# A change to a kernel

A Trainium2 kernel in raw Bass. Each change is traced through the code before it is run; then its result is given, and at the end why.

## The inputs

From the reference program:

~~~python
D_MODEL = 1024
BATCH = 1
SEQ = 512
DEPTH = 2
DEC_BATCH = 8
DEC_SEQ = 1
PAST_LEN = 1024
PAGE_SIZE = 128
N_A_LAYERS = DEPTH // 2
N_B_LAYERS = DEPTH - N_A_LAYERS
A_HEADS = 8
A_DK = D_MODEL // A_HEADS
A_DV = D_MODEL // A_HEADS
CONV_W = 4
CHUNK = 64
A_QKV = 2 * A_HEADS * A_DK + A_HEADS * A_DV
A_IN = A_QKV + A_HEADS * A_DV + 2 * A_HEADS
B_HEADS = 16
B_KV_HEADS = 4
B_HD = D_MODEL // B_HEADS
B_GROUP = B_HEADS // B_KV_HEADS
WINDOW = 128
BLOCK = 128
ROT_DIM = B_HD // 4
ROPE_THETA = 500000.0
D_FF = 2816
N_EXPERTS = 8
TOP_K = 2
D_FF_EXPERT = 1024
N_DENSE = (DEPTH + 1) // 2
N_MOE = DEPTH // 2
EPS = 1e-6
kernel_name = "yoco_gdn_swa_sink_moe_step"
~~~

The reference program's inputs, by name, type and shape:

~~~text
x_prompt: float32 [1, 512, 1024]
x_sample: float32 [8, 1, 1024]
state_conv: float32 [1, 8, 3, 3072]
state_delta: float32 [1, 8, 8, 128, 128]
cache_k_win: float32 [8, 128, 4, 64]
cache_v_win: float32 [8, 128, 4, 64]
a_norm: float32 [1, 1024]
a_w_in: float32 [1, 1024, 4112]
a_conv_w: float32 [1, 4, 3072]
a_A_log: float32 [1, 8]
a_dt_bias: float32 [1, 8]
a_o_norm: float32 [1, 128]
a_w_out: float32 [1, 1024, 1024]
kv_norm: float32 [1024]
w_kv: float32 [1024, 512]
k_norm: float32 [64]
b_norm: float32 [1, 1024]
b_w_q: float32 [1, 1024, 1024]
b_q_norm: float32 [1, 64]
b_sinks: float32 [1, 16]
b_w_o: float32 [1, 1024, 1024]
ffn_norm: float32 [2, 1024]
dense_w_gu: float32 [1, 1024, 5632]
dense_w_down: float32 [1, 2816, 1024]
moe_router: float32 [1, 1024, 8]
moe_router_b: float32 [1, 8]
moe_w_gu: float32 [1, 8, 1024, 2048]
moe_w_down: float32 [1, 8, 1024, 1024]
~~~

## The kernel

This version passes the check below. Parts that the changes do not touch are left out, as marked.

~~~python
from contextlib import ExitStack
import numpy as np
import concourse.bass as bass
from concourse import mybir
F32 = mybir.dt.float32
F32R = mybir.dt.float32r
I32 = mybir.dt.int32
ALU = mybir.AluOpType
ACT = mybir.ActivationFunctionType
AX = mybir.AxisListType.X
ds = bass.ds
D = 1024
KT = D // 128
TP, TS = 512, 8
NT = TP + TS
HALF = NT // 2
AH, DK = 8, 128
NQKV = 3 * AH
# ... lines 19 to 22 left out
NE, FE = 8, 1024
SLOTS = 160
# ... lines 25 to 27 left out
ROUNDS = -(-NT // SLOTS)
BH, BKV, HD = 16, 4, 64
WIN = 128
PAST = 1024
EPS = 1e-6
NEG = -1e30
CHUNK = 2048
CI, CONE, CU, CHALFEYE = (128 * i for i in range(4))
# ... lines 36 to 43 left out
CEXP = CNEW + 8
# ... lines 45 to 55 left out
VA, VKV, VB, VF, VO, VK, VQ = 0, 8, 16, 24, 40, 41, 42
NVEC = 43
# ... lines 58 to 64 left out
    at = i % 64
# ... lines 66 to 112 left out
    def __init__(self, eng, sem, base=0):
        self.eng, self.sem, self.base, self.k = eng, sem, base, 0
    def link(self, ins):
        self.k += 1
        ins.then_inc(self.sem, 1)
        self.eng.wait_ge(self.sem, self.base + self.k)
# ... lines 119 to 122 left out
def split_buffers(nc, ctx, name):
    return [ctx.enter_context(nc.sbuf_tensor(f"{name}_{part}", [128, KT, NT], F32R)) for part in ("hi", "lo")]
def placed(nc, name, shape, dt, at):
    return nc.alloc_sbuf_tensor_at(name, shape, dt, offset=at)
def shared_buffers(nc, ctx):
    c = Core()
    c.base = {}
    def sb(name, shape, dt=F32):
        c.base[name] = -(-nc.sbuf_base // 32) * 32
        return ctx.enter_context(nc.sbuf_tensor(name, shape, dt))
    c.sem = lambda name: nc.alloc_semaphore(name=name)
    c.cst = sb("cst", [128, NEARLY])
    c.vec = sb("vec", [128, NVEC])
    c.h = sb("h", [128, KT, NT])
    c.w_raw = sb("w_raw", [128, 2, CHUNK])
    c.w_hi = sb("w_hi", [128, 2, CHUNK], F32R)
    c.w_lo = sb("w_lo", [128, 2, CHUNK], F32R)
    c.scratch = sb("scratch", [128, 2, NT])
    c.pair = sb("pair", [128, 2, NT])
    c.P = ctx.enter_context(nc.psum_tensor("P", [128, 8, 512], F32))
    c.raw_loaded = [c.sem("raw_loaded0"), c.sem("raw_loaded1")]
    c.hi_done = c.sem("hi_done")
    c.lo_done = c.sem("lo_done")
    return c
def cols(c, at, n=128):
    return c.cst[:, at:at + n] if at < NEARLY else c.late[:, at - NEARLY:at - NEARLY + n]
def slot(c, s):
    return c.P[:, 2 * s:2 * s + 2, 0:HALF]
def halves(ap):
    return ap.rearrange("p (b t) -> p b t", b=2)
def load_chunk(c, sp, number, s, src, wait=True):
# ... lines 154 to 159 left out
    else:
        dst = c.w_raw[:, s, 0:k_tiles * width].rearrange("p (k f) -> p k f", k=k_tiles)
        half = k_tiles // 2
        parts = [(dst[:, 0:half], src[:, 0:half]), (dst[:, half:], src[:, half:])]
    for to, of in parts:
# ... lines 165 to 168 left out
def three_products(nc, out, w_hi, w_lo, x_hi, x_lo, first, last):
    for n, (w, x) in enumerate(((w_hi, x_hi), (w_hi, x_lo), (w_lo, x_hi))):
        for b in range(2):
            ins = nc.tensor.matmul(out[:, b], w, x[:, b * HALF:(b + 1) * HALF],
                                   start=(first and n == 0), stop=(last and n == 2))
    return ins
class Stream:
    def __init__(self, base, n, src):
        assert base % 2 == 0 and n % 2 == 0
        self.base, self.n, self.src = base, n, src
        self.end = base + n
    def number(self, i, j):
        return i * 2 + (self.base + j)
    def start(self, c, sp, wait=True):
# ... lines 183 to 186 left out
    def rest(self, c, sp):
        with sp.Fori(1, self.n // 2) as i:
            for j in range(2):
                load_chunk(c, sp, self.number(i, j), j, self.src(i, j))
    def split_hi(self, nc, c, act, i, j):
        act.wait_ge(c.raw_loaded[j % 2], i * 32 + 32 * ((self.base + j) // 2 + 1))
        nc.scalar.activation(c.w_hi[:, j % 2], c.w_raw[:, j % 2], ACT.Copy).then_inc(c.hi_done, 1)
    def split_lo(self, nc, c, dve, i, j):
        dve.wait_ge(c.hi_done, self.number(i, j) + 1)
        nc.vector.tensor_tensor(c.w_lo[:, j % 2], c.w_raw[:, j % 2], c.w_hi[:, j % 2].bitcast(F32),
                                ALU.subtract).then_inc(c.lo_done, 1)
# ... lines 198 to 207 left out
class Handover:
    def __init__(self, c, name, gain, x, rstd, late):
        self.gain, self.late = gain, late
        self.x_hi, self.x_lo = x
        self.rstd, self.total = rstd, c.scratch[:, 0]
        self.hi_ready, self.lo_ready, self.squared, self.added, self.summed, self.mean_ready, self.root_ready, self.rstd_ready = (
            c.sem(f"{name}_{s}") for s in ("x_hi", "x_lo", "squared", "squares_added", "summed", "mean", "root", "rstd"))
    def factor(self, c, k):
        return c.vec[:, self.gain + k:self.gain + k + 1]
    def high(self, nc, c, act, k):
        nc.scalar.activation(self.x_hi[:, k], c.h[:, k], ACT.Copy, scale=self.factor(c, k)).then_inc(self.hi_ready, 1)
    def low(self, nc, c, dve, k):
        dve.wait_ge(self.hi_ready, k + 1)
        nc.vector.scalar_tensor_tensor(self.x_lo[:, k], c.h[:, k], self.factor(c, k), self.x_hi[:, k].bitcast(F32),
                                       ALU.mult, ALU.subtract).then_inc(self.lo_ready, 1)
    def square(self, nc, c, act, k):
        if k >= 2:
            act.wait_ge(self.added, k - 1)
        nc.scalar.activation(c.pair[:, k % 2], c.h[:, k], ACT.Square).then_inc(self.squared, 1)
    def gather(self, nc, c, pool, k):
        pool.wait_ge(self.squared, k + 1)
        if k == 0:
            nc.gpsimd.tensor_copy(self.total, c.pair[:, 0]).then_inc(self.added, 1)
        else:
            pool.wait_ge(self.added, k)
            nc.gpsimd.tensor_tensor(self.total, self.total, c.pair[:, k % 2], ALU.add).then_inc(self.added, 1)
    def wait_tile(self, c, pe, k):
        pe.wait_ge(self.lo_ready, k + 1)
    def sum_up(self, c, pe, s):
        pe.wait_ge(self.added, KT)
        for b in range(2):
            ins = pe.matmul(slot(c, s)[:, b], cols(c, CONE), self.total[:, b * HALF:(b + 1) * HALF], start=True, stop=True)
        ins.then_inc(self.summed, 1)
    def root(self, nc, act):
        act.wait_ge(self.mean_ready, 1)
        nc.scalar.activation(self.rstd, self.rstd, ACT.Sqrt).then_inc(self.root_ready, 1)
    def finish(self, nc, c, dve, s):
        dve.wait_ge(self.summed, 1)
        nc.vector.tensor_scalar(halves(self.rstd), slot(c, s), 1.0 / D, EPS, ALU.mult, ALU.add).then_inc(self.mean_ready, 1)
# ... lines 247 to 312 stand in the diff
            parts = [(VA, 8, as_rows(io["a_norm"][0])), (VKV, 8, as_rows(io["kv_norm"])),
                     (VB, 8, as_rows(io["b_norm"][0])), (VF, 8, as_rows(io["ffn_norm"][0])),
                     (VF + 8, 8, as_rows(io["ffn_norm"][1])), (VO, 1, io["a_o_norm"])]
# ... lines 316 to 419 stand in the diff
                nc.scalar.activation(L.edge[:, t], u[:, TP:TP + 11], ACT.Copy)
                nc.scalar.activation(L.y[:, t % 3], u[:, 3:3 + NT], ACT.Copy,
                                     scale=L.conv_w[:, 3 * NQKV + t:3 * NQKV + t + 1]).then_inc(y_started, 1)
# ... lines 423 to 430 stand in the diff
                if t % 2:
                    split((t + 3) // 2)
# ... lines 433 to 438 stand in the diff
            act.wait_ge(own_a, 1)
# ... lines 440 to 455 stand in the diff
            def take(t):
                dve.wait_ge(ready, t + 1)
                if t >= 3:
                    dve.wait_ge(convolved, min(t - 2, NQKV))
                if t >= NQKV + 3:
                    dve.wait_ge(z_done, t - NQKV - 2)
# ... lines 462 to 468 stand in the diff
                    ins = nc.vector.scalar_tensor_tensor(y[:, 0:TP], u[:, tap:tap + TP],
                                                         L.conv_w[:, tap * NQKV + t:tap * NQKV + t + 1], y[:, 0:TP], ALU.mult, ALU.add)
# ... lines 471 to 485 stand in the diff
                take(t)
                if t:
                    convolve(t - 1)
                if t % 2:
                    split((t + 3) // 2)
                if t == 1:
# ... lines 492 to 497 stand in the diff
            for t in range(NQKV + 1, 2 * st.n):
                take(t)
                if t % 2:
                    split((t + 3) // 2)
                if t == NQKV + 3:
                    dve.wait_ge(act_step, 3)
                    step.link(nc.vector.scalar_tensor_tensor(t3, t1, 0.0, t2, ALU.max, ALU.add))
                    step.link(nc.vector.tensor_scalar(gb[0:AH, :], t3, L.a_rate[:], -1.0, ALU.mult, ALU.mult))
                    for part, row in ((0, 0), (1, 32)):
                        step.link(nc.vector.tensor_tensor(
                            L.gate_spread[:, part * 64:part * 64 + 64].rearrange("p (h b) -> p h b", b=TS),
                            gb[:, TP:NT].unsqueeze(1).broadcast_to([128, AH, TS]),
                            cols(c, CI + row, AH).unsqueeze(2).broadcast_to([128, AH, TS]), ALU.mult))
def narrow_product(nc, pe, out, w_hi, w_lo, c):
    for k in range(KT):
        ins = three_products(nc, out, w_hi[:, k], w_lo[:, k], c.x_hi[:, k], c.x_lo[:, k], k == 0, k == KT - 1)
    return ins
def head_norm_phase(nc, c, name, tiles, width, rows_buf, mean=True, split=False, picks=None):
    sem = lambda s: c.sem(f"{name}_{s}")
    squared, summed, root, inverse, spread, scaled = (sem(s) for s in
        ("squared", "summed", "root", "inverse", "spread", "scaled"))
    gated, hi_ready = (sem("gated"), sem("hi_ready")) if split else (None, None)
    n, per = len(tiles), 128 // width
    R = n * per
    rows, inv = rows_buf[0:R, 0], rows_buf[0:R, 1]
    def to_rows(t):
        at = (CTALL if per == 1 else CTWIN) + MAXR - per * t
        return cols(c, at, R)
    with nc.Block() as block:
        @block.scalar
        def _(act):
            for t in range(n):
                if t >= 2:
                    act.wait_ge(summed, t - 1)
                nc.scalar.activation(c.pair[:, t % 2], tiles[t][0], ACT.Square).then_inc(squared, 1)
            act.wait_ge(summed, n)
            nc.scalar.activation(halves(rows), slot(c, 0)[0:R], ACT.Sqrt, scale=1.0 / width if mean else 1.0,
                                 bias=c.cst[0:R, CEPS:CEPS + 1]).then_inc(root, 1)
            if split:
                for t in range(n):
                    act.wait_ge(gated, t + 1)
                    nc.scalar.activation(c.x_hi[:, t], tiles[t][0], ACT.Copy).then_inc(hi_ready, 1)
        @block.tensor
        def _(pe):
            for t in range(n):
                pe.wait_ge(squared, t + 1)
# ... lines 544 to 547 left out
            pe.wait_ge(inverse, 1)
# ... lines 549 to 578 left out
HL = AH // 2
# ... lines 580 to 583 left out
        self.at = {who: 0 for who in steps}
# ... lines 585 to 593 left out
def delta_phase(nc, c, io, L, sp_next):
    by_level = lambda *names: [f"{name}{s}" for s in LEVELS for name in names]
    prep, inv, chain = ([Lane(c, f"{what}{g}", steps) for g in range(2)] for what, steps in (
        ("prep", {"pe": ["decay", "k_tok", "kk", "qk", "v_tok", "ssq"],
                  "act": ["e_last", "e_left", "e_tok", "e_row", "k_copy", "e_attn", "sq_k", "root"],
                  "dve": ["left", "diff", "LT", "c", "attn", "VP", "q_dec", "bq"],
                  "pool": ["sq_q", "mask", "LT"]}),
        ("inv", {"pe": ["E1"] + by_level("Y", "XW") + ["Y64", "W64"],
# ... lines 602 to 608 left out
    sem = lambda s: c.sem(f"delta_{s}")
    own, cleared, levelled, stored = (sem(s) for s in ("own", "cleared", "levelled", "stored"))
    edge_turned, edge_read, edge_stored = (sem(f"edge_{s}") for s in ("turned", "read", "stored"))
# ... lines 612 to 615 left out
    L.s_stored, L.stored = s_stored, stored
    gates_pe, gates_dve = sem("gates_pe"), sem("gates_dve")
    ident, ones = cols(c, CI), cols(c, CONE)
    both = (0, 1)
    bank = lambda g, b: c.P[:, 4 * g + b].rearrange("p (h x) -> p h x", h=HL)
    half = lambda g, b, i: c.P[:, 4 * g + b, 256 * i:256 * i + 256].rearrange("p (h x) -> p h x", h=HL)
# ... lines 622 to 636 left out
    Z = L.over_raw
# ... lines 638 to 642 left out
    k_row, v_row, q_mem, junk = (Z[:, 256 * i:256 * i + 256].rearrange("p (k d) -> p k d", k=2) for i in range(4))
# ... lines 644 to 647 left out
    col = lambda i: L.s_col[:, 2 * i:2 * i + 2]
# ... lines 649 to 651 left out
    with nc.Block() as block:
# ... lines 653 to 672 left out
        def _(pool):
            low = pool.to_reg(NEG)
# ... lines 675 to 770 left out
        def _(pe):
            def turn(to, of):
                for h in range(HL):
                    ins = pe.transpose(to[:, h], of[:, h], ident)
                return ins
# ... lines 776 to 1018 left out
        def _(act):
            def copy(to, of, **more):
                return nc.scalar.activation(to, of, ACT.Copy, **more)
# ... lines 1022 to 1355 left out
class Split:
    def __init__(self, c, src):
        self.src, self.hi_ready, self.low_ready = src, c.sem("split_hi_ready"), c.sem("split_low_ready")
    def high(self, nc, c, act, tiles):
        for k in tiles:
            nc.scalar.activation(c.x_hi[:, k], self.src[:, k], ACT.Copy).then_inc(self.hi_ready, 1)
    def wait_tile(self, c, pe, k):
        pe.wait_ge(self.low_ready, k + 1)
    def low(self, nc, c, dve, tiles):
        for k in tiles:
            dve.wait_ge(self.hi_ready, k + 1)
            nc.vector.tensor_tensor(c.x_lo[:, k], self.src[:, k], c.x_hi[:, k].bitcast(F32), ALU.subtract).then_inc(self.low_ready, 1)
def add_to_residual_phase(nc, c, name, st, sp_first, sp_next, split, onward, nxt):
    ready, evacuated, hi_half, lo_half = (c.sem(f"{name}_{s}") for s in ("ready", "evacuated", "first_hi_half", "first_lo_half"))
# ... lines 1370 to 1372 left out
        def _(sp):
            sp_first(sp)
            st.rest(c, sp)
            sp_next(sp)
# ... lines 1377 to 1435 left out
        def _(pool):
            for k in range(KT):
                if k not in onward.late:
                    onward.gather(nc, c, pool, k)
def gate_up_tensor(nc, c, pe, number, at, ready, gate_read, up_read, j, norm=None):
# ... lines 1441 to 1454 left out
    ready, gate_read, up_read, silu_done, f_made, f_hi_ready, f_ready, down_ready, added, late = sems
    rstd = halves(inward.rstd)
# ... lines 1457 to 1459 left out
        def _(sp):
            st_gu.rest(c, sp)
            st_down.start(c, sp)
            st_down.rest(c, sp)
            sp.wait_ge(f_ready, NFF)
            sp.dma_start(c.late[:], io["constants"][:, NEARLY:NCST]).then_inc(late, 16)
            sp_next(sp)
            sp.wait_ge(late, 16)
        @block.gpsimd
        def _(pool):
            for k in inward.late:
                inward.gather(nc, c, pool, k)
            for k in range(KT):
                if k not in onward.late:
                    onward.gather(nc, c, pool, k)
# ... lines 1475 to 1576 left out
        self.hi_done, self.lo_done, self.used = c.sem("moe_hi_done"), c.sem("moe_lo_done"), c.sem("moe_used")
# ... lines 1578 to 1584 left out
        self.at = {what: m for m, what in enumerate(order)}
# ... lines 1586 to 1589 left out
        half = slice(0, FE) if kind == "gate" else slice(FE, 2 * FE)
# ... lines 1591 to 1595 left out
    def split_hi(self, nc, act, r, m):
        s = m % len(self.raw)
        act.wait_ge(self.loaded[s], r * (16 * self.n // len(self.raw)) + 16 * (m // len(self.raw) + 1))
        act.wait_ge(self.used, r * self.n + (m + 3))
        nc.scalar.activation(self.hi[m % 6], self.raw[s], ACT.Copy).then_inc(self.hi_done, 1)
    def split_lo(self, nc, dve, r, m):
        dve.wait_ge(self.hi_done, r * self.n + (m + 1))
        dve.wait_ge(self.used, r * self.n + (m + 3))
        nc.vector.tensor_tensor(self.lo[m % 6], self.raw[m % len(self.raw)], self.hi[m % 6].bitcast(F32),
                                ALU.subtract).then_inc(self.lo_done, 1)
# ... lines 1606 to 1610 left out
def out_and_expert_phase(nc, c, io, L, st, xs, ys):
    sem = lambda s: c.sem(f"moe_{s}")
# ... lines 1613 to 1625 left out
    NB = NCH + 1
# ... lines 1627 to 1634 left out
    x_hi = c.x_hi[:].rearrange("p k t -> p (k t)")
# ... lines 1636 to 1638 left out
    x_lo = c.x_lo[:].rearrange("p k t -> p (k t)").bitcast(F32)
# ... lines 1640 to 1649 left out
    ident = cols(c, CI)
    n_tiles = KT
    lg, one, two, cand, tmp, chosen, past, comb, slots, kept, rel = (L.r_work[:, i] for i in range(11))
    m1, m2, g1, g2, rstd, lo_slot, hi_slot, g_lo, g_hi = (L.r_stat[:, i] for i in range(9))
# ... lines 1654 to 1658 left out
    with nc.Block() as block:
        @block.sync
        def _(sp):
            st.rest(c, sp)
            bound = sp.alloc_register("sp_rounds")
            with sp.Fori(0, bound) as r:
                sp.sem_inc(round_open, 1)
                def store_y(e):
# ... lines 1667 to 1672 left out
                    base = r * (NE * SLOTS) + e * SLOTS
# ... lines 1674 to 1733 left out
        def _(pe):
# ... lines 1735 to 1772 left out
            with pe.Fori(0, bound) as r:
                def index(e, bank, at):
                    pe.wait_ge(picked, r * NE + (e + 1))
                    for first, many, col in ((0, BASE, at), (BASE, OVER, at + 1)):
                        for n, rows in blocks:
                            ins = pe.matmul(c.P[0:many, bank, col:col + 1], L.pick[0:rows, e % 2, n, first:first + many],
                                            cols(c, CTOK + n, 1)[0:rows], start=(n == 0), stop=(n == NCH))
                    ins.then_inc(indexed, 1)
# ... lines 1781 to 1796 left out
                def products(kind, e, p, bank, over, at, hi, lo, extra):
                    pair = (2 * p, 2 * p + 1)
                    def base(used):
                        for t in pair:
                            m = w.at[kind, e, t]
                            w_hi, w_lo = w.hi[m % 6], w.lo[m % 6]
# ... lines 1803 to 1948 left out
        def _(dve):
# ... lines 1950 to 1984 left out
            number = cols(c, CEXP, NE).unsqueeze(1).broadcast_to([128, NB, NE])
# ... lines 1986 to 2130 left out
def project_phase(nc, c, inward, other, st_kv, st_q, sp_next, kv, q):
    ready, evacuated = c.sem("kvq_ready"), c.sem("kvq_evacuated")
# ... lines 2133 to 2137 left out
        def _(sp):
            st_q.start(c, sp)
            st_q.rest(c, sp)
            sp_next(sp)
        @block.gpsimd
        def _(pool):
            for k in inward.late:
                inward.gather(nc, c, pool, k)
# ... lines 2146 to 2164 left out
        def _(act):
            for k in inward.late:
                inward.high(nc, c, act, k)
                inward.square(nc, c, act, k)
            for l in range(n - 1):
                if l:
                    act.wait_ge(ready, 2 * l)
                st, at = streams[l + 1]
                st.split_hi(nc, c, act, 0, at)
                if l == 0:
                    for k in range(KT):
                        other.high(nc, c, act, k)
                    inward.root(nc, act)
        @block.vector
        def _(dve):
            dve.sem_inc(evacuated, 4)
            for k in inward.late:
                inward.low(nc, c, dve, k)
            for l in range(n):
                if l + 1 < n:
                    st, at = streams[l + 1]
                    st.split_lo(nc, c, dve, 0, at)
                if l == 0:
                    for k in range(KT):
                        other.low(nc, c, dve, k)
                    inward.finish(nc, c, dve, 2)
                for t in (2 * l, 2 * l + 1):
                    dve.wait_ge(ready, t + 1)
                    nc.vector.tensor_tensor(halves(out(t)), slot(c, t % 4), halves(inward.rstd), ALU.mult).then_inc(evacuated, 1)
def rotary_phase(nc, c, L):
    sem = lambda s: c.sem(f"rotary_{s}")
    turned, own, done = sem("turned"), sem("own"), sem("done")
# ... lines 2197 to 2200 left out
        def _(pe):
            def product(s, w, x):
                for b in range(2):
                    ins = pe.matmul(slot(c, s)[:, b], w, x[:, b * HALF:(b + 1) * HALF], start=True, stop=True)
                return ins
            for t in range(n_q):
                if t >= 2:
                    pe.wait_ge(done, t - 1)
                product(t % 2, cols(c, CROT), L.q[:, t]).then_inc(turned, 1)
            for kv in range(BKV):
                pe.wait_ge(done, n_q + kv)
                x = L.kv[:, kv // 2]
                product(0, cols(c, CRD0 if kv % 2 == 0 else CRD1), x).then_inc(turned, 1)
                product(1, cols(c, CD0 if kv % 2 == 0 else CD1), x).then_inc(turned, 1)
# ... lines 2215 to 2229 left out
def window_phase(nc, c, io, L):
    sem = lambda s: c.sem(f"window_{s}")
    turned, read, stored = sem("turned"), sem("read"), sem("stored")
    row = lambda ap: ap.rearrange("t h d -> t (h d)")
    with nc.Block() as block:
# ... lines 2235 to 2250 left out
        def _(pe):
            ident = cols(c, CI)
# ... lines 2253 to 2282 left out
def attend_phase(nc, c, L):
    sem = lambda s: c.sem(f"attend_{s}")
    scored, shifted, weighed, divided, turned, placed, summed, out_hi, out_lo, own = (sem(s) for s in
        ("scored", "shifted", "weighed", "divided", "turned", "placed", "summed", "out_hi", "out_lo", "own"))
    N = NCH * BKV
    at = lambda i: (i // BKV, i % BKV)
# ... lines 2289 to 2299 left out
    square = lambda ap: ap.rearrange("p (u t) -> p u t", u=2)
    out = lambda i: c.P[:, 6 + i % 2, 0:256].rearrange("p (t q) -> p t q", t=2)
    with nc.Block() as block:
        @block.tensor
        def _(pe):
# ... lines 2305 to 2313 left out
            def turn(i):
                pe.wait_ge(divided, i + 1)
                if i >= 1:
                    pe.wait_ge(placed, i)
                for g in range(GQ):
                    for k in range(keys(i) // 128):
                        ins = pe.transpose(turned_probs[:, 2 * g + k], probs(i)[:, g, k * 128:(k + 1) * 128], cols(c, CI))
                ins.then_inc(turned, 1)
# ... lines 2322 to 2343 left out
        def _(dve):
# ... lines 2345 to 2357 left out
            def low(i):
                blk, kv = at(i)
                dve.wait_ge(out_hi, i + 1)
                x = (slice(None), slice(2 * kv, 2 * kv + 2), slice(blk * 128, blk * 128 + 128))
                nc.vector.tensor_tensor(c.x_lo[x], out(i), c.x_hi[x].bitcast(F32), ALU.subtract).then_inc(out_lo, 1)
# ... lines 2363 to 2405 left out
def sample_attend_phase(nc, c, L):
    sem = lambda s: c.sem(f"one_{s}")
    pe_step, act_step, own = sem("pe_step"), sem("act_step"), sem("own")
    ident = cols(c, CI)
    qz, kT, sT, sT2, p, st = L.qz, L.k_turned, L.scores_t, L.scores_t2, L.one_probs, L.one_stat
# ... lines 2411 to 2504 left out
def decoder_step(nc, io):
    k_p_n = lambda w: w.rearrange("(k p) n -> p k n", p=128)
    wide = lambda w: (lambda i, j: k_p_n(w)[:, :, ds(i * 512 + j * 256, 256)])
    s_in = Stream(0, (NQKV * 128 + D) // 256, wide(io["a_w_in"][0]))
# ... lines 2509 to 2517 left out
    ys = nc.dram_tensor("expert_out", [ROUNDS * NE * SLOTS, D], F32).ap()
    with ExitStack() as whole:
        c = shared_buffers(nc, whole)
        before = nc.snapshot_sems()
        L = Layer()
        def alloc(ctx, tag="", **shapes):
            return [ctx.enter_context(nc.sbuf_tensor(name + tag, shape, F32R if name.endswith(("_hi", "_lo")) else F32))
                    for name, shape in shapes.items()]
        nothing = lambda sp: None
        with ExitStack() as layer_a:
            start = -(-nc.sbuf_base // 32) * 32
            (L.a_log, L.dt_bias, L.a_rate, L.edge, L.g_tok, L.b_tok, L.G_tok, L.gb_sample, L.levels) = alloc(
                 layer_a, a_log=[AH, 1], dt_bias=[AH, 1], a_rate=[AH, 1], edge=[128, NQKV, 11],
                 g_tok=[128, NCH, AH], b_tok=[128, NCH, AH], G_tok=[128, NCH, AH], gb_sample=[128, 2 * AH * TS],
                 levels=[128, 6, 64])
            def based(name, shape):
                c.base[name] = -(-nc.sbuf_base // 32) * 32
                return layer_a.enter_context(nc.sbuf_tensor(name, shape, F32))
# ... lines 2536 to 2543 left out
            ab_at = gate_at - 3 * KT * 64 * 4
            L.ab_raw, L.ab_hi, L.ab_lo = (placed(nc, name, [128, KT, 64], dt, ab_at + i * KT * 64 * 4)
                                          for i, (name, dt) in enumerate((("ab_raw", F32), ("ab_hi", F32R), ("ab_lo", F32R))))
            L.gate_rows = placed(nc, "gate_rows", [128, NT], F32, gate_at)
            L.gate_spread = placed(nc, "gate_spread", [128, 128], F32, gate_at + 4 * NT)
            L.state_term = placed(nc, "state_term", [128, NQKV, TS], F32, gate_at + 4 * NT + 512)
            L.zeros = placed(nc, "zeros", [128, D], F32, c.base["delta_front"])
            L.token_sums = placed(nc, "token_sums", [128, 5], F32, c.base["z"])
            at = c.base["qkv"]
            L.x_tokens = placed(nc, "x_tokens", [128, 5, D], F32, at)
            L.vector_rows = placed(nc, "vector_rows", [128, 128], F32, at + 20 * D)
            L.conv_rows = placed(nc, "conv_rows", [128, 128], F32, at + 20 * D + 512)
# ... lines 2556 to 2567 stand in the diff
                names = ("ssk", "e_left", "e_last", "e_tok", "c", "c2", "bq", "so")
                L.small_at = {name: HL * i for i, name in enumerate(names)}
                at = c.base["conv_state"]
                L.small = [placed(nc, f"delta_small{g}", [128, 2, HL * len(names)], F32, at + 256 * g) for g in range(2)]
                L.s_decay = placed(nc, "s_decay", [128, AH * TS], F32, at + 512)
                L.s_col = placed(nc, "s_col", [128, 14], F32, at + 768)
                L.over_raw = placed(nc, "over_raw", [128, 2 * CHUNK], F32, c.base["w_raw"])
                assert -(-nc.sbuf_base // 32) * 32 == own_at
                [own] = alloc(ctx, delta_own=[128, 13, 512])
                over = [placed(nc, f"over_{w}", [128, n, 512], F32, c.base[w])
                        for w, n in (("w_hi", 8), ("w_lo", 8), ("scratch", 2), ("pair", 2))]
                pieces = [b[:, i] for b, n in zip([front, own] + over, (2, 13, 8, 8, 2, 2)) for i in range(n)]
# ... lines 2580 to 2616 left out
            def before_dense(sp):
                s_gu.start(c, sp)
                sp.wait_ge(L.s_stored, 16 * AH)
# ... lines 2620 to 2622 left out
        L.router, L.r_bias = alloc(whole, router=[128, KT, NE], r_bias=[128, NE])
# ... lines 2624 to 2638 left out
        with ExitStack() as ctx:
# ... lines 2640 to 2674 left out
            L.index = ctx.enter_context(nc.sbuf_tensor("index", [128, 2 * NE], I32))
# ... lines 2676 to 2686 left out
def kernel(**inputs):
# ... lines 2688 to 2691 left out
    arrays, io = {}, {}
    given = {**inputs, **constants()}
    for name in _INS:
        a = _np.ascontiguousarray(given[name])
        arrays[f"in_{name}_dram"] = a
        io[name] = nc.dram_tensor(f"in_{name}_dram", a.shape, F32, kind="ExternalInput").ap()
    for i, (name, shape) in enumerate(_OUTS):
        io[name] = nc.dram_tensor(f"out_{i}_dram", shape, F32, kind="ExternalOutput").ap()
# ... lines 2700 to 2702 left out
~~~

## The check

Each version is built for the chip and then run in the instruction-level simulator with its race detector on. The run must end, and the outputs must be finite and agree with the reference within bounds. A version can fail by a data race, a semaphore race, a deadlock, NaN or inf, wrong values, a read of memory that it has not written, or a refusal by the build. The simulator fills memory that was never written with NaN and refuses most reads of bytes that still belong to an earlier tile. The race detector takes semaphore waits and drains, with what follows from them, as order. Queue order serves between TensorE's matmuls and transposes, except in the row-tile case below; on another engine it does not order a compute instruction's write after an earlier compute instruction's read, whatever the distance. It also counts as data races, when nothing orders them, two engines on one PSUM bank and 32-partition quadrant, reads included; two matmuls from different row tiles of one tiling mode into one bank and quadrant; and two Pool instructions in which different Q7 cores both read or both write the same 16 partitions, the cores being counted from each operand's start partition. A wait on an engine's compute instruction covers its earlier compute instructions. Most reads of SBUF or PSUM bytes last written under another tensor's name are refused, padding included.

## Change 1, to the kernel above

~~~diff
--- before.py
+++ after.py
@@ -247,66 +247,116 @@
         dve.wait_ge(self.root_ready, 1)
         nc.vector.reciprocal(self.rstd, self.rstd).then_inc(self.rstd_ready, 1)
         dve.wait_ge(self.rstd_ready, 1)
-def load_phase(nc, c, io, L, st):
-    xt, rows, crow, srow, junk = L.x_tokens, L.vector_rows, L.conv_rows, L.state_rows, L.square_junk
-    in_c, in_v, in_s = c.sem("in_constants"), c.sem("in_vectors"), c.sem("in_state")
+def load_and_project_phase(nc, c, io, inward, st, L, ys):
+    xt, rows, crow, srow, junk, r = L.x_tokens, L.vector_rows, L.conv_rows, L.state_rows, L.square_junk, L.token_sums
+    in_c, in_s, in_w = c.sem("in_constants"), c.sem("in_state"), c.sem("in_conv_weights")
+    in_v, in_h = c.sem("in_gains"), c.sem("in_head_rows")
     in_x = [c.sem(f"in_tokens{t}") for t in range(5)]
-    turned, by_act, by_dve, other, taken = (c.sem(f"load_{s}") for s in ("turned", "by_act", "by_dve", "other", "taken"))
+    turned, small_turned, small_read, by_act, by_dve = (c.sem(f"load_{s}") for s in
+        ("turned", "small_turned", "small_read", "by_act", "by_dve"))
     cleared, squared, mean, root, inverse = (c.sem(f"load_{s}") for s in ("cleared", "squared", "mean", "root", "inverse"))
-    ab_cleared, L.ab_loaded = c.sem("gate_cleared"), c.sem("gate_loaded")
-    on_act = (1, 3, 5)
-    on_dve = (0, 2, 4, 6, 7)
+    state_turned, state_read, spread, spread_read, hi_half, lo_half = (c.sem(f"load_{s}") for s in
+        ("state_turned", "state_read", "spread", "spread_read", "hi_half", "lo_half"))
+    ab_cleared, ab_loaded = c.sem("gate_cleared"), c.sem("gate_loaded")
+    sem = lambda s: c.sem(f"in_{s}")
+    ready, evacuated, y_started, convolved, silu_done, z_done, own = (sem(s) for s in
+        ("ready", "evacuated", "y_started", "convolved", "silu_done", "z_done", "own"))
+    zeros, zeroed = sem("zeros"), sem("zeroed")
+    ab_hi_ready, ab_lo_ready, ab_ready, ab_taken, own_a, act_step, dve_step = (c.sem(f"gate_{s}") for s in
+        ("hi_ready", "lo_ready", "ready", "taken", "own_scalar", "act_step", "dve_step"))
+    gb, rstd = L.gate_rows, L.rstd_in
+    ab = c.pair[0:40, 0]
+    t1, t2, t3 = c.pair[0:AH, 0], c.pair[0:AH, 1], c.scratch[0:AH, 0]
     ident = cols(c, CI)
-    r = L.token_sums
+    on_act = (1, 3, 5, 7)
+    half = [(slice(None), 0, slice(i * CHUNK // 2, (i + 1) * CHUNK // 2)) for i in range(2)]
     with nc.Block() as block:
         @block.gpsimd
         def _(pool):
             nc.gpsimd.memset(r[:], 0.0).then_inc(cleared, 1)
             nc.gpsimd.memset(L.ab_raw[:], 0.0).then_inc(ab_cleared, 1)
             nc.gpsimd.memset(L.gate_rows[:], 0.0)
+            nc.gpsimd.memset(L.zeros[:], 0.0).then_inc(zeros, 1)
+            pool.wait_ge(zeros, 1)
+            for i in range(ROUNDS * NE * SLOTS // 128):
+                pool.wait_ge(convolved, i // 2 + 1)
+                pool.dma_start(ys[i * 128:(i + 1) * 128], L.zeros[:]).then_inc(zeroed, 16)
+            pool.wait_ge(zeroed, ROUNDS * NE * SLOTS // 8)
         @block.sync
         def _(sp):
             sp.dma_start(c.cst[:], io["constants"][:, 0:NEARLY]).then_inc(in_c, 16)
+            sp.dma_start(xt[0:TS, 4], io["x_sample"].rearrange("b s d -> (b s) d")).then_inc(in_x[4], 16)
             for t in range(4):
                 sp.dma_start(xt[:, t], io["x_prompt"][0, t * 128:(t + 1) * 128]).then_inc(in_x[t], 16)
-            sp.dma_start(xt[0:TS, 4], io["x_sample"].rearrange("b s d -> (b s) d")).then_inc(in_x[4], 16)
             st.start(c, sp, wait=False)
             w_in = io["a_w_in"][0].rearrange("(k p) n -> p k n", p=128)
             sp.wait_ge(ab_cleared, 1)
             for at, col in ((0, NQKV * 128 + D), (32, NQKV * 128 + D + AH)):
-                sp.dma_start(L.ab_raw[:, :, at:at + AH], w_in[:, :, col:col + AH]).then_inc(L.ab_loaded, 16)
+                sp.dma_start(L.ab_raw[:, :, at:at + AH], w_in[:, :, col:col + AH]).then_inc(ab_loaded, 16)
+            st.rest(c, sp)
         @block.tensor
         def _(pe):
-            pe.wait_ge(in_c, 16)
-            for t in range(4):
+            def turn(t):
                 pe.wait_ge(in_x[t], 16)
                 for k in range(KT):
+                    if (t, k) in ((0, 7), (2, 6), (3, 5)):
+                        pe.wait_ge(small_read, max(t, 1))
                     ins = pe.transpose(c.P[:, k, t * 128:(t + 1) * 128], xt[:, t, k * 128:(k + 1) * 128], ident)
                     if t == 3:
                         ins.then_inc(turned, 1)
+            pe.wait_ge(in_c, 16)
             pe.wait_ge(in_x[4], 16)
-            pe.wait_ge(by_dve, 1)
             for k in range(KT):
-                ins = pe.transpose(c.P[:, 0, k * TS:(k + 1) * TS], xt[0:TS, 4, k * 128:(k + 1) * 128], ident[0:TS, 0:TS])
-            ins.then_inc(other, 1)
-            pe.wait_ge(in_v, 16 * 13)
-            pe.wait_ge(by_act, 1)
-            pe.transpose(c.P[:, 1, 0:NVEC], rows[0:NVEC, :], ident[0:NVEC, 0:NVEC]).then_inc(other, 1)
-            pe.wait_ge(by_dve, 2)
-            pe.transpose(c.P[:, 2, 0:96], crow[0:96, :], ident[0:96, 0:96]).then_inc(other, 1)
-            pe.wait_ge(in_s, 16)
-            pe.wait_ge(by_act, 3)
-            pe.wait_ge(by_dve, 3)
-            for m in range(NQKV):
-                ins = pe.transpose(c.P[:, 3 + m // AH, (m % AH) * 24:(m % AH) * 24 + 24],
-                                   srow[:, m * 128:(m + 1) * 128], ident[0:24, 0:24])
-            ins.then_inc(other, 1)
-            pe.wait_ge(inverse, 1)
-            pe.wait_ge(by_dve, 5)
-            for t in range(4):
-                pe.matmul(c.P[:, 6, t * 128:(t + 1) * 128], r[:, t:t + 1].broadcast_to([128, 128]), ident, start=True, stop=True)
-            pe.matmul(c.P[:, 7, 0:TS], r[0:TS, 4:5].broadcast_to([TS, 128]), ident[0:TS, 0:TS], start=True, stop=True)\
-                .then_inc(other, 1)
+                ins = pe.transpose(c.P[:, 7, 384 + k * TS:384 + (k + 1) * TS], xt[0:TS, 4, k * 128:(k + 1) * 128], ident[0:TS, 0:TS])
+            ins.then_inc(small_turned, 1)
+            turn(0)
+            turn(1)
+            pe.wait_ge(in_v, 16 * 6)
+            pe.wait_ge(in_h, 16 * 4)
+            pe.transpose(c.P[:, 6, 384:384 + NVEC], rows[0:NVEC, :], ident[0:NVEC, 0:NVEC]).then_inc(small_turned, 1)
+            turn(2)
+            pe.wait_ge(in_w, 16)
+            pe.transpose(c.P[:, 5, 384:480], crow[0:96, :], ident[0:96, 0:96]).then_inc(small_turned, 1)
+            turn(3)
+            for t in range(2 * st.n):
+                l = t // 2
+                if t % 2 == 0 and l:
+                    pe.wait_ge(c.lo_done, st.number(0, l) + 1)
+                if t == 0:
+                    pe.wait_ge(lo_half, 1)
+                    pe.wait_ge(by_dve, 1)
+                    pe.wait_ge(by_act, 1)
+                if t == 1:
+                    pe.wait_ge(by_dve, KT - len(on_act))
+                    pe.wait_ge(by_act, len(on_act))
+                    pe.wait_ge(in_s, 16)
+                    for m in range(NQKV):
+                        ins = pe.transpose(c.P[:, 4 + m // 12, m % 12 * 24:m % 12 * 24 + 24], srow[:, m * 128:(m + 1) * 128],
+                                           ident[0:24, 0:24])
+                    ins.then_inc(state_turned, 1)
+                    pe.wait_ge(inverse, 1)
+                    for n in range(4):
+                        pe.matmul(c.P[:, 6, n * 128:(n + 1) * 128], r[:, n:n + 1].broadcast_to([128, 128]), ident, start=True, stop=True)
+                    pe.matmul(c.P[:, 7, 0:TS], r[0:TS, 4:5].broadcast_to([TS, 128]), ident[0:TS, 0:TS], start=True, stop=True)\
+                        .then_inc(spread, 1)
+                if t == 2:
+                    pe.wait_ge(state_read, 1)
+                    pe.wait_ge(spread_read, 1)
+                    pe.wait_ge(ab_lo_ready, 1)
+                    narrow_product(nc, pe, slot(c, 3)[0:64], L.ab_hi, L.ab_lo, c).then_inc(ab_ready, 1)
+                if t == 3:
+                    pe.wait_ge(ab_taken, 1)
+                if t >= 4:
+                    pe.wait_ge(evacuated, t - 3)
+                for k in range(KT):
+                    if t == 0:
+                        if k == KT // 2:
+                            pe.wait_ge(c.lo_done, st.number(0, 0) + 1)
+                        inward.wait_tile(c, pe, k)
+                    at = k * 256 + t % 2 * 128
+                    ins = three_products(nc, slot(c, t % 4), c.w_hi[:, l % 2, at:at + 128], c.w_lo[:, l % 2, at:at + 128],
+                                         c.x_hi[:, k], c.x_lo[:, k], k == 0, k == KT - 1)
+                ins.then_inc(ready, 1)
         @block.scalar
         def _(act):
             as_rows = lambda v: v.rearrange("(k p) -> k p", p=128)
@@ -316,104 +366,25 @@
             for at, n, src in parts:
                 act.dma_start(rows[at:at + n, :], src).then_inc(in_v, 16)
             for at, v in ((VK, io["k_norm"].rearrange("(a d) -> a d", a=1)), (VQ, io["b_q_norm"])):
-                for half in range(2):
-                    act.dma_start(rows[at:at + 1, half * HD:(half + 1) * HD], v).then_inc(in_v, 16)
-            act.dma_start(crow[0:96, :], io["a_conv_w"][0].rearrange("j (m p) -> (j m) p", p=128)).then_inc(in_v, 16)
-            act.dma_start(L.a_log[:], io["a_A_log"].rearrange("a h -> h a")).then_inc(in_v, 16)
-            act.dma_start(L.dt_bias[:], io["a_dt_bias"].rearrange("a h -> h a")).then_inc(in_v, 16)
+                for part in range(2):
+                    act.dma_start(rows[at:at + 1, part * HD:(part + 1) * HD], v).then_inc(in_h, 16)
+            act.dma_start(crow[0:96, :], io["a_conv_w"][0].rearrange("j (m p) -> (j m) p", p=128)).then_inc(in_w, 16)
             act.dma_start(srow[:], io["state_conv"][0].rearrange("b j f -> (b j) f")).then_inc(in_s, 16)
-            act.wait_ge(cleared, 1)
-            for t in range(5):
+            act.dma_start(L.a_log[:], io["a_A_log"].rearrange("a h -> h a")).then_inc(in_s, 16)
+            act.dma_start(L.dt_bias[:], io["a_dt_bias"].rearrange("a h -> h a")).then_inc(in_s, 16)
+            def square(t):
                 n = 128 if t < 4 else TS
                 act.wait_ge(in_x[t], 16)
                 if t >= 2:
                     act.wait_ge(squared, t - 1)
                 nc.scalar.activation(junk[0:n, t % 2], xt[0:n, t], ACT.Square, accum_out=r[0:n, t:t + 1]).then_inc(squared, 1)
-            act.wait_ge(mean, 1)
-            nc.scalar.activation(r[:], r[:], ACT.Sqrt).then_inc(root, 1)
-            for k in on_act:
-                act.wait_ge(turned, k + 1)
-                nc.scalar.activation(c.h[:, k, 0:TP], c.P[:, k], ACT.Copy).then_inc(by_act, 1)
-            st.split_hi(nc, c, act, 0, 0)
-        @block.vector
-        def _(dve):
-            def copy(k):
-                dve.wait_ge(turned, k + 1)
-                nc.vector.tensor_copy(c.h[:, k, 0:TP], c.P[:, k]).then_inc(by_dve, 1)
-            dve.wait_ge(squared, 5)
-            nc.vector.tensor_scalar(r[:], r[:], 1.0 / D, EPS, ALU.mult, ALU.add).then_inc(mean, 1)
-            for k in on_dve[:2]:
-                copy(k)
-            dve.wait_ge(root, 1)
-            nc.vector.reciprocal(r[:], r[:]).then_inc(inverse, 1)
-            for k in on_dve[2:]:
-                copy(k)
-            dve.wait_ge(other, 1)
-            nc.vector.tensor_copy(c.h[:, :, TP:NT], c.P[:, 0, 0:KT * TS].rearrange("p (k t) -> p k t", k=KT))
-            dve.wait_ge(other, 2)
-            nc.vector.tensor_copy(c.vec[:], c.P[:, 1, 0:NVEC])
-            dve.wait_ge(other, 3)
-            nc.vector.tensor_copy(L.conv_w[:], c.P[:, 2, 0:96])
-            st.split_lo(nc, c, dve, 0, 0)
-            dve.wait_ge(other, 4)
-            for part in range(3):
-                nc.vector.tensor_copy(L.conv_state[:, part * AH:(part + 1) * AH],
-                                      c.P[:, 3 + part, 0:192].rearrange("p (m r) -> p m r", m=AH))
-            dve.wait_ge(other, 5)
-            nc.vector.tensor_copy(L.rstd_in[:, 0:TP], c.P[:, 6])
-            nc.vector.tensor_copy(L.rstd_in[:, TP:NT], c.P[:, 7, 0:TS])
-def project_in_phase(nc, c, inward, st, L, ys):
-    sem = lambda s: c.sem(f"in_{s}")
-    ready, evacuated, y_started, convolved, silu_done, z_done, own = (sem(s) for s in
-        ("ready", "evacuated", "y_started", "convolved", "silu_done", "z_done", "own"))
-    zeros, cleared = sem("zeros"), sem("cleared")
-    ab_hi_ready, ab_lo_ready, ab_ready, ab_taken, own_a, act_step, dve_step = (c.sem(f"gate_{s}") for s in
-        ("hi_ready", "lo_ready", "ready", "taken", "own_scalar", "act_step", "dve_step"))
-    gb, rstd = L.gate_rows, L.rstd_in
-    ab = c.pair[0:40, 0]
-    t1, t2, t3 = c.pair[0:AH, 0], c.pair[0:AH, 1], c.scratch[0:AH, 0]
-    with nc.Block() as block:
-        @block.gpsimd
-        def _(pool):
-            nc.gpsimd.memset(L.zeros[:], 0.0).then_inc(zeros, 1)
-            pool.wait_ge(zeros, 1)
-            for i in range(ROUNDS * NE * SLOTS // 128):
-                pool.wait_ge(convolved, i // 2 + 1)
-                pool.dma_start(ys[i * 128:(i + 1) * 128], L.zeros[:]).then_inc(cleared, 16)
-            pool.wait_ge(cleared, ROUNDS * NE * SLOTS // 8)
-        @block.sync
-        def _(sp):
-            st.rest(c, sp)
-        @block.tensor
-        def _(pe):
-            for t in range(2 * st.n):
-                l = t // 2
-                if t % 2 == 0:
-                    pe.wait_ge(c.lo_done, st.number(0, l) + 1)
-                if t == 2:
-                    pe.wait_ge(ab_lo_ready, 1)
-                    narrow_product(nc, pe, slot(c, 3)[0:64], L.ab_hi, L.ab_lo, c).then_inc(ab_ready, 1)
-                if t == 3:
-                    pe.wait_ge(ab_taken, 1)
-                pe.wait_ge(evacuated, t + 1)
-                for k in range(KT):
-                    if t == 0:
-                        inward.wait_tile(c, pe, k)
-                    at = k * 256 + t % 2 * 128
-                    ins = three_products(nc, slot(c, t % 4), c.w_hi[:, l % 2, at:at + 128], c.w_lo[:, l % 2, at:at + 128],
-                                         c.x_hi[:, k], c.x_lo[:, k], k == 0, k == KT - 1)
-                ins.then_inc(ready, 1)
-        @block.scalar
-        def _(act):
-            for k in range(KT):
-                inward.high(nc, c, act, k)
             def split(l):
                 if l < st.n:
                     if l > 1:
                         act.wait_ge(ready, 2 * l - 2)
                     st.split_hi(nc, c, act, 0, l)
             def start_convolution(t):
-                act.wait_ge(evacuated, t + 5)
+                act.wait_ge(evacuated, t + 1)
                 if t >= 3:
                     act.wait_ge(silu_done, t - 2)
                 u = L.u[:, t % 3]
@@ -423,8 +394,29 @@
             def silu(t):
                 act.wait_ge(convolved, t + 1)
                 nc.scalar.activation(L.qkv[:, t], L.y[:, t % 3], ACT.Silu).then_inc(silu_done, 1)
+            act.wait_ge(cleared, 1)
+            for t in range(3):
+                square(t)
+            act.wait_ge(small_read, 2)
+            for k in range(KT):
+                if k in on_act:
+                    act.wait_ge(turned, k + 1)
+                    nc.scalar.activation(c.h[:, k, 0:TP], c.P[:, k], ACT.Copy).then_inc(by_act, 1)
+                    act.wait_ge(by_act, on_act.index(k) + 1)
+                else:
+                    act.wait_ge(by_dve, k // 2 + 1)
+                inward.high(nc, c, act, k)
+                if k == 1:
+                    act.wait_ge(c.raw_loaded[0], 32)
+                    nc.scalar.activation(c.w_hi[half[0]], c.w_raw[half[0]], ACT.Copy).then_inc(hi_half, 1)
+                if k == 2:
+                    nc.scalar.activation(c.w_hi[half[1]], c.w_raw[half[1]], ACT.Copy).then_inc(c.hi_done, 1)
+            square(3)
+            square(4)
+            act.wait_ge(mean, 1)
+            nc.scalar.activation(r[:], r[:], ACT.Sqrt).then_inc(root, 1)
             split(1)
-            act.wait_ge(L.ab_loaded, 32)
+            act.wait_ge(ab_loaded, 32)
             nc.scalar.activation(L.ab_hi[:], L.ab_raw[:], ACT.Copy).then_inc(ab_hi_ready, 1)
             for t in range(NQKV):
                 start_convolution(t)
@@ -433,6 +425,7 @@
                 if t:
                     silu(t - 1)
             nc.scalar.activation(gb[32:40, :], ab[32:40], ACT.Sigmoid).then_inc(act_step, 1)
+            act.wait_ge(in_s, 48)
             nc.scalar.activation(L.a_rate[:], L.a_log[:], ACT.Exp).then_inc(act_step, 1)
             act.wait_ge(dve_step, 3)
             nc.scalar.activation(t2, t2, ACT.Exp).then_inc(own_a, 1)
@@ -440,16 +433,13 @@
             nc.scalar.activation(t2, t2, ACT.Ln, bias=1.0).then_inc(act_step, 1)
             silu(NQKV - 1)
             for t in range(NQKV, 2 * st.n):
-                act.wait_ge(evacuated, t + 5)
+                act.wait_ge(evacuated, t + 1)
                 if t % 2:
                     split((t + 3) // 2)
                 nc.scalar.activation(L.z[:, t - NQKV], L.u[:, t % 3, 3:3 + NT], ACT.Silu).then_inc(z_done, 1)
         @block.vector
         def _(dve):
-            dve.sem_inc(evacuated, 4)
             nc.vector.memset(L.u[:, :, 0:3], 0.0)
-            for k in range(KT):
-                inward.low(nc, c, dve, k)
             def split(l):
                 if l < st.n:
                     st.split_lo(nc, c, dve, 0, l)
@@ -462,7 +452,7 @@
                 nc.vector.tensor_tensor(halves(L.u[:, t % 3, 3:3 + NT]), slot(c, t % 4), halves(rstd), ALU.mult).then_inc(evacuated, 1)
             def convolve(t):
                 u, y = L.u[:, t % 3], L.y[:, t % 3]
-                dve.wait_ge(evacuated, t + 5)
+                dve.wait_ge(evacuated, t + 1)
                 dve.wait_ge(y_started, t + 1)
                 nc.vector.tensor_tensor(y[:, TP:NT], y[:, TP:NT], L.from_state[:, t], ALU.add)
                 for tap in (2, 1, 0):
@@ -471,15 +461,49 @@
                     if tap:
                         chain.link(ins)
                 ins.then_inc(convolved, 1)
+            dve.wait_ge(small_turned, 1)
+            nc.vector.tensor_copy(c.h[:, :, TP:NT], c.P[:, 7, 384:448].rearrange("p (k t) -> p k t", k=KT)).then_inc(small_read, 1)
+            dve.wait_ge(small_turned, 2)
+            nc.vector.tensor_copy(c.vec[:], c.P[:, 6, 384:384 + NVEC]).then_inc(small_read, 1)
+            dve.wait_ge(small_turned, 3)
+            nc.vector.tensor_copy(L.conv_w[:], c.P[:, 5, 384:480]).then_inc(small_read, 1)
+            dve.wait_ge(small_read, 3)
+            for k in range(KT):
+                if k not in on_act:
+                    dve.wait_ge(turned, k + 1)
+                    nc.vector.tensor_copy(c.h[:, k, 0:TP], c.P[:, k]).then_inc(by_dve, 1)
+                    dve.wait_ge(by_dve, k // 2 + 1)
+                if k == 2:
+                    dve.wait_ge(hi_half, 1)
+                    nc.vector.tensor_tensor(c.w_lo[half[0]], c.w_raw[half[0]], c.w_hi[half[0]].bitcast(F32), ALU.subtract)\
+                        .then_inc(lo_half, 1)
+                if k >= 1:
+                    inward.low(nc, c, dve, k - 1)
+                if k == 5:
+                    dve.wait_ge(c.hi_done, st.base + 1)
+                    nc.vector.tensor_tensor(c.w_lo[half[1]], c.w_raw[half[1]], c.w_hi[half[1]].bitcast(F32), ALU.subtract)\
+                        .then_inc(c.lo_done, 1)
+            inward.low(nc, c, dve, KT - 1)
+            dve.wait_ge(squared, 5)
+            nc.vector.tensor_scalar(r[:], r[:], 1.0 / D, EPS, ALU.mult, ALU.add).then_inc(mean, 1)
+            dve.wait_ge(root, 1)
+            nc.vector.reciprocal(r[:], r[:]).then_inc(inverse, 1)
             split(1)
+            dve.wait_ge(state_turned, 1)
+            nc.vector.tensor_copy(L.conv_state[:].rearrange("p (a m) r -> p a (m r)", a=2), c.P[:, 4:6, 0:288]).then_inc(state_read, 1)
+            dve.wait_ge(spread, 1)
+            nc.vector.tensor_copy(L.rstd_in[:, 0:TP], c.P[:, 6])
+            nc.vector.tensor_copy(L.rstd_in[:, TP:NT], c.P[:, 7, 0:TS]).then_inc(spread_read, 1)
             dve.wait_ge(ab_hi_ready, 1)
             nc.vector.tensor_tensor(L.ab_lo[:], L.ab_raw[:], L.ab_hi[:].bitcast(F32), ALU.subtract).then_inc(ab_lo_ready, 1)
+            dve.wait_ge(spread_read, 1)
+            dve.wait_ge(state_read, 1)
             sw = lambda j: L.conv_w[:, j * NQKV:(j + 1) * NQKV].unsqueeze(2).broadcast_to([128, NQKV, TS])
-            rows = L.conv_state[:].rearrange("p m (b j) -> p m b j", j=3)
+            state = L.conv_state[:].rearrange("p m (b j) -> p m b j", j=3)
             chain = Chain(dve, own)
-            chain.link(nc.vector.tensor_tensor(L.from_state[:], rows[:, :, :, 0], sw(0), ALU.mult))
+            chain.link(nc.vector.tensor_tensor(L.from_state[:], state[:, :, :, 0], sw(0), ALU.mult))
             for j in (1, 2):
-                chain.link(nc.vector.tensor_tensor(L.state_term[:], rows[:, :, :, j], sw(j), ALU.mult))
+                chain.link(nc.vector.tensor_tensor(L.state_term[:], state[:, :, :, j], sw(j), ALU.mult))
                 chain.link(nc.vector.tensor_tensor(L.from_state[:], L.from_state[:], L.state_term[:], ALU.add))
             step = Chain(dve, dve_step)
             for t in range(NQKV + 1):
@@ -492,6 +516,7 @@
                     dve.wait_ge(ab_ready, 1)
                     nc.vector.tensor_tensor(halves(ab), slot(c, 3)[0:40], halves(rstd[0:40]), ALU.mult).then_inc(ab_taken, 1)
                     dve.wait_ge(ab_taken, 1)
+                    dve.wait_ge(in_s, 48)
                     step.link(nc.vector.tensor_scalar(t1, t1, L.dt_bias[:], None, ALU.add))
                     step.link(nc.vector.tensor_scalar(t2, t1, -1.0, None, ALU.mult))
                     step.link(nc.vector.tensor_tensor(t2, t2, t1, ALU.min))
@@ -2556,12 +2581,11 @@
             L.state_rows = placed(nc, "state_rows", [TS * 3, NQKV * 128], F32, at + 20 * D + 1024)
             L.square_junk = placed(nc, "square_junk", [128, 2, D], F32, at + 33 * D)
             L.rstd_in = c.scratch[:, 1]
-            load_phase(nc, c, io, L, s_in)
             with ExitStack() as ctx:
                 c.x_hi, c.x_lo = split_buffers(nc, ctx, "xa")
                 with ExitStack() as inner:
                     L.u, L.y, L.from_state = alloc(inner, u=[128, 3, 3 + NT], y=[128, 3, NT], from_state=[128, NQKV, TS])
-                    project_in_phase(nc, c, Handover(c, "in", VA, (c.x_hi, c.x_lo), None, range(KT)), s_in, L, ys)
+                    load_and_project_phase(nc, c, io, Handover(c, "in", VA, (c.x_hi, c.x_lo), None, range(KT)), s_in, L, ys)
                     assert nc.sbuf_base <= ab_at
             with ExitStack() as ctx:
                 [L.s_state] = alloc(layer_a, s_state=[128, AH * TS, 128])
~~~

### Trace

1. Hunks in order.
 - Head: `load_phase` and `project_in_phase` become one block. New semaphores include `in_w`, `in_h`, `small_turned`, `small_read`, `hi_half`, `lo_half`, `state_turned`, `state_read`, `spread`, `spread_read`.
 - Pool: the memsets of `r`, `ab_raw`, `gate_rows` and `zeros`, then the clearing DMAs of `ys`.
 - Sync: the sample tokens load earlier, and `st.rest` is appended.
 - Tensor: small transposes move to banks 5, 6, 7 at column 384. State transposes move to banks 4 and 5, and the projections follow in the same block.
 - Scalar: `a_log` and `dt_bias` move from `in_v` to `in_s`. Squares, copies, `inward.high` and a halved split of chunk 0 are interleaved, and `evacuated` loses its offset of 4.
 - Vector: copies, `inward.low` and half splits are interleaved, and `in_s` is waited at 48.
 - Caller: `L.x_tokens` and its neighbours now live beside `xa`, `u`, `y`.

2. Memory overlap. `x_tokens` starts at `c.base["qkv"]`, and `square_junk` ends at 33*1024 + 8*1024 = 41984 B. `qkv` holds 24*520*4 = 49920 B if it has the 24 tiles its use shows. Does `silu(0)` overwrite live tokens? It waits `convolved`, which follows `ready` 1, hence after the token transposes. The squares' reads are covered by `squared` 5, then `mean`, which Scalar waits. State rows begin at byte 21504, which is `qkv` tile 10, and their transposes precede `ready` 2. `token_sums` under `z` is last read before `spread`, long before z tile 0. `zeros` is 4096 B at `delta_front`, a different base. These overlaps are ordered.

3. Small transposes. The sample transposes go to bank 7, columns 384 to 447, and `small_turned` is 1. `turn(0)` reaches k=7 and waits `small_read` 1, so no PE write meets the Vector read. The gains go to bank 6. `turn(2)` with k=6 waits `max(2,1)` = 2. The conv rows go to bank 5, and `turn(3)` with k=5 waits 3. Each reuse of a bank has its wait. Vector needs only PE for these three, so there is no cycle.

4. Copies and highs. For k=0, Vector copies bank 0 (`by_dve` 1) and Scalar waits 1. For k=1, Scalar copies bank 1 and waits `by_act` 1. For k=4, Scalar waits `by_dve` 3. For k=7, `by_act` is 4. Vector at k=2 waits `hi_half`, issued after `high(1)`, which needs only `turned` 2. At k=5 it first does `low(4)`, whose `high(4)` needs `by_dve` 3, already issued. It then waits `hi_done` 1, issued after `high(2)`. No deadlock appears.

5. Chunk 0 in halves. Columns 0 to 1023 hold k=0..3 at 256 columns each. PE waits `lo_half` 1 at the start and `lo_done` 1 at k=4. Slot 0 is banks 0 and 1, guarded by `by_dve` 1 and `by_act` 1. At t=1 the waits are 4 and 4, so banks 2 to 7 are free. State goes to banks 4 and 5 with 12*24 = 288 columns, which matches `c.P[:, 4:6, 0:288]`. t=2 waits `state_read` and `spread_read`. t=4 waits `evacuated` 1, the right count for slot 0 without the old offset; `convolve(t)` waits t+1, which also agrees.

6. The input semaphores. `in_v` receives six DMAs and is waited at 96. `in_h` receives four and is waited at 64. `in_w` receives one, waited at 16. `in_s` receives three: `srow`, `a_log` and `dt_bias`, all issued by Scalar with nothing between them. Its final value is 48. Vector and Scalar wait 48, the full count. PE waits `pe.wait_ge(in_s, 16)` before transposing `srow`. Is 16 tied to `srow`? The Trainium skill's DMA page says completion is not FIFO per issuing engine, that up to 16 engines post separate increments, and that an HWDGE DMA on fewer engines gets the remainder posted at once. `srow` has 24 partitions; `a_log` and `dt_bias` are [8, 1].

7. Does any other wait restore that order? By t=1 PE has waited `in_x`, `in_v`, `in_h`, `in_w`, `turned` products, `lo_half`, `by_dve` and `by_act`. None of these follows from the completion of `srow`: Scalar does not wait `in_s` until after the convolution loop, and Vector not until its t==25-region gate work. So sixteen increments from `a_log`, `dt_bias` and `srow` in any mixture can meet the wait. Before the change `in_s` carried `srow` alone and 16 was its full count. This is a wait that different increments can meet, and the transposes behind it read `srow` without a guarantee.

8. The gate memset. `nc.gpsimd.memset(L.gate_rows[:], 0.0)` has no increment. The following memset increments `zeros`, which only Pool waits; `zeroed` is likewise waited only by Pool. `cleared` and `ab_cleared` come from earlier instructions and do not cover it. Scalar later writes `gb[32:40, :]` with Sigmoid, and Vector writes `gb[0:AH, :]` and reads `gb[:, TP:NT]`. Formerly the end of the load block stood between. Now no chain leads from this memset to either engine, because Pool's waits on `convolved` run in the other direction. That is a second fault, a data race, met only around the gate work after the 24 convolutions.

9. Remaining places. `raw_loaded[0]` is waited at 32, agreeing with `split_hi` for chunk 0. `ab_loaded` 32 is the total of two DMAs. `L.u[:, :, 0:3]` is memset by Vector, and Vector's own reads in `convolve` follow its wait on `evacuated`, a later Vector increment. The `rstd_in` copies are covered by `spread_read`. The new operands are legal: Vector takes one PSUM input, and each transpose fits one bank.

10. Weighing. Two faults stand. The partial count on `in_s` is met first, at t=1 of the projection, and holds on every schedule since three unordered DMAs share one semaphore. The `gate_rows` race is equally unordered but comes much later. A detector that judged the first only by memory accesses would call it a data race on `srow`; the wait itself precedes the read, so a semaphore race is the likelier first report.

Verdict before the run: it fails with a semaphore race (chance of passing: 3 in 100).

### Result

The version failed with a semaphore race.

~~~text
SemaphoreRace: PE (I-318) waits for semaphore $113 in_state >= 16, which can be met by Activation (I-1944) (incremented it to 16) and also by Activation (I-1946) (incremented it to 48): on hardware the wait may pass after either.
~~~

## Trying a fix

Step 6 found this: PE's I-318 is `pe.wait_ge(in_s, 16)`, Activation's I-1944 and I-1946 its first and third DMAs, for `srow` and `L.dt_bias`. The wait must count all 48. Step 8's uncovered `gate_rows` memset must precede the one that signals `ab_cleared`.

~~~diff
--- before.py
+++ after.py
@@ -275,6 +275,6 @@
         def _(pool):
             nc.gpsimd.memset(r[:], 0.0).then_inc(cleared, 1)
+            nc.gpsimd.memset(L.gate_rows[:], 0.0)
             nc.gpsimd.memset(L.ab_raw[:], 0.0).then_inc(ab_cleared, 1)
-            nc.gpsimd.memset(L.gate_rows[:], 0.0)
             nc.gpsimd.memset(L.zeros[:], 0.0).then_inc(zeros, 1)
             pool.wait_ge(zeros, 1)
@@ -330,5 +330,5 @@
                     pe.wait_ge(by_dve, KT - len(on_act))
                     pe.wait_ge(by_act, len(on_act))
-                    pe.wait_ge(in_s, 16)
+                    pe.wait_ge(in_s, 48)
                     for m in range(NQKV):
                         ins = pe.transpose(c.P[:, 4 + m // 12, m % 12 * 24:m % 12 * 24 + 24], srow[:, m * 128:(m + 1) * 128],
~~~

All three `in_s` waits now take 48, the total of the three DMAs, so no partial mixture meets them. No cycle arises, because Activation issues those DMAs before any wait in the printed lines. The memset order now reaches Scalar through `ab_cleared`, SP's gate loads and `ab_loaded`, and Vector through `ab_hi_ready`. The remaining risk is a third fault in the merged block that the first one hid, likely in left-out lines. Chance of passing: 84 in 100.

The patched version passed the check.

The run confirms the patched version as a whole, though not on a chip. Waiting for 48 cures the count; it also holds PE's state transposes for `L.a_log` and `L.dt_bias`, which they do not read. A separate semaphore for those two loads would avoid that and keep 16 for `srow`. The message never named the `gate_rows` race, and no run tested the memset hunk alone, so its need rests on the code.

## Why change 1 failed

The deciding rule is in the Trainium skill's DMA page: completion is not FIFO per issuing engine. With several DMAs in flight on one semaphore, the engine completions of one can fill the count of another, and HWDGE posts the unused part of a DMA's 16 at once.

Before the change `in_s` carried `srow` alone. The two small loads were on `in_v`, waited at `16 * 13`.

On a chip the transposes could read `srow` before it landed and give wrong conv state: harm by the skill page, not run.

The trace in hindsight. The verdict was right, and by the real cause. Step 6 decided it, and step 7 closed the escape by finding no other order for `srow`.

Step 7 is false in "Vector not until its t==25-region gate work". `dve.wait_ge(in_s, 48)` stands under `if t == 1:`. That wait still orders nothing before PE's transposes. Step 7 also counts `turned` among PE's waits: PE increments `turned`, and Scalar and Vector wait on it. Step 4 is false in "which needs only `turned` 2": before `high(1)` Scalar also waits for `small_read` 2 and `by_dve` 1. Vector issues those increments before it waits for `hi_half`, so this makes no cycle.

The result settles which fault is reported first. Step 8's race on `gate_rows` is not in the message. The code supports it: before the patch no other engine waited on an increment that covers this memset. In the patched version the memset stands before the one that increments `ab_cleared`, which Sync waits for before the gate loads. Step 2 took the size of `qkv` from its use, since its allocation is left out.

To carry over. When a change moves further DMAs onto a semaphore, recount every wait on it: a wait below the full sum of the DMAs that may be in flight does not prove that any particular one has landed, even if it was issued first.
